# A change to a kernel

A Trainium2 kernel in Tile. Each change is traced through the code before it is run; then its result is given, and at the end why.

## The inputs

From the reference program:

~~~python
D_MODEL = 1024
BATCH = 1
SEQ = 512
DEPTH = 2
CHUNK = 64
D_MIX = D_MODEL
GLA_DV = 96
GLA_DK = 48
GLA_WIDTH = 3 * D_MODEL // 8
GLA_HEADS = GLA_WIDTH // GLA_DV
GLA_KEY_WIDTH = GLA_HEADS * GLA_DK
GLA_GATE_RANK = 16
GLA_GATE_TAU = 16.0
CONV_WIDTH = D_MODEL // 4
CONV_KERNEL = 31
ATT_HEAD_DIM = 64
ATT_WIDTH = 3 * D_MODEL // 8
ATT_HEADS = ATT_WIDTH // ATT_HEAD_DIM
ATT_LEFT_CHUNKS = 8
ATT_BAND_CHUNKS = ATT_LEFT_CHUNKS + 1
ATT_BAND = ATT_BAND_CHUNKS * CHUNK
MAX_REL_DIST = 128
N_REL = 2 * MAX_REL_DIST + 1
D_FF = 4 * D_MODEL
EPS = 1e-6
NEG_INF = -1e30
IN_SIZES = (
    GLA_KEY_WIDTH,
    GLA_KEY_WIDTH,
    GLA_WIDTH,
    GLA_WIDTH,
    GLA_GATE_RANK,
    2 * CONV_WIDTH,
    ATT_WIDTH,
    ATT_WIDTH,
    ATT_WIDTH,
)
D_IN = int(sum(IN_SIZES))
IN_SPLITS = [int(s) for s in np.cumsum(IN_SIZES)[:-1]]
kernel_name = "hybrid_gla_conformer_chunkattn_encoder"
_first_inputs = setup_inputs
_narrow_inputs = setup_inputs
~~~

The reference program's inputs, by name, type and shape:

~~~text
x: float32 [1, 512, 1024]
norm_mix: float32 [2, 1024]
w_in: float32 [2, 1024, 2832]
w_gla_gate: float32 [2, 16, 192]
b_gla_gate: float32 [2, 192]
gla_norm: float32 [2, 384]
w_dw: float32 [2, 31, 256]
b_dw: float32 [2, 256]
conv_ln_g: float32 [2, 256]
conv_ln_b: float32 [2, 256]
rel_bias: float32 [2, 6, 257]
w_out: float32 [2, 1024, 1024]
norm_ffn: float32 [2, 1024]
w_up: float32 [2, 1024, 4096]
w_down: float32 [2, 4096, 1024]
norm_final: float32 [1024]
~~~

## The kernel

This version passes the check below.

~~~python
from contextlib import ExitStack, nullcontext
import concourse.bass as bass
import concourse.tile as tile
from concourse import mybir
from concourse._compat import with_exitstack
F32 = mybir.dt.float32
F32R = mybir.dt.float32r
AF = mybir.ActivationFunctionType
ALU = mybir.AluOpType
AX = mybir.AxisListType
P = 128
DM = 1024
T = 512
NT = T // P
KT = DM // P
DEPTH = 2
CHUNK = 64
NCH = T // CHUNK
GH, GDK, GDV = 4, 48, 96
GP = 64
GTAU = 16.0
CW, CK = 256, 31
AH, AD = 6, 64
FF = 4 * DM
EPS = 1e-6
NEG = -1e30
MAXREL = 128
N_IN, N_UP = 9, 32
OUT_K = ((5, 6, 3, 4), (0, 1, 2, 7))
CHA = 192 + 288
CHB = 96 + 384
CHC = 384
NC3 = 3 * P
PAIRS0 = ((0, "vv"), (2, "pp"), (4, "pp"), (6, "pp"))
PAIRS1 = ((0, "v"), (1, "v"), (2, "pp"), (4, "vv"), (6, "pv"))
GRAIN = 2
SBUFS, RAWBUFS, HIBUFS = 61, 4, 4
PACE = (
    (0, 0, 0.2),
    (0, 0, 0.5),
    (0.25, 0, 0.4),
    (0.15, 0, 0.45),
    (0.3, 0.1, 0.55),
    (0.35, 0.4, 0.4),
    (0.4, 0.6, 0.8),
    (0.3, 0.35),
)
NWARM = 8
C_NM, C_NF, C_DW, C_BD, C_LG, C_LB, NCOL = 0, 8, 16, 78, 80, 82, 84
K_ID, K_TRI, K_IND, K_QS, NK = 0, 128, 256, 258, 259
@with_exitstack
def encoder_kernel(
    ctx: ExitStack,
    tc: tile.TileContext,
    xT: bass.AP,
    wc: bass.AP,
    wo: bass.AP,
    wm: bass.AP,
    wta: bass.AP,
    wtb: bass.AP,
    wtc: bass.AP,
    cols_d: bass.AP,
    wgate: bass.AP,
    gnorm: bass.AP,
    relx: bass.AP,
    nfin: bass.AP,
    consts: bass.AP,
    out: bass.AP,
):
    nc = tc.nc
    cp = ctx.enter_context(tc.tile_pool(name="cp", bufs=1))
    wp = ctx.enter_context(tc.tile_pool(name="wp", bufs=1))
    sp = ctx.enter_context(tc.tile_pool(name="sp", bufs=1))
    pp = ctx.enter_context(tc.tile_pool(name="pp", bufs=1, space=bass.MemoryType.PSUM))
    def s_tile(name, dt=F32):
        return sp.tile([P, T], dt, tag="s", bufs=SBUFS, name=name)
    def small(shape, name):
        return sp.tile(shape, F32, tag="sm", bufs=24, name=name)
    def mm_ps(name):
        return pp.tile([P, T], F32, tag="mm", bufs=3, name=name)
    def aux_ps(name):
        return pp.tile([P, T], F32, tag="aux", bufs=5, name=name)
    hT = [cp.tile([P, T], F32, name=f"hT{k}") for k in range(KT)]
    kc = cp.tile([P, NK], F32, name="kc")
    ones = cp.tile([P, P], F32, name="ones")
    ones_r = cp.tile([P, P], F32R, name="ones_r")
    tri_r = cp.tile([P, P], F32R, name="tri_r")
    nf = cp.tile([P, KT], F32, name="nf")
    eps = cp.tile([P, 1], F32, name="eps")
    ksp = [cp.tile([P, 2, GH, GP], F32, name=f"ksp{i}") for i in range(2)]
    hp = [cp.tile([P, CK - 1 + T], F32, name=f"hp{i}") for i in range(2)]
    ident = kc[:, K_ID : K_ID + P]
    tri = kc[:, K_TRI : K_TRI + P]
    ind = kc[:, K_IND : K_IND + 2]
    qsc = kc[:, K_QS : K_QS + 1]
    ahead = [False]
    def prep(src, n, name):
        raw = wp.tile([P, n], F32, tag="wraw", bufs=RAWBUFS, name=f"r_{name}")
        hi = wp.tile([P, n], F32R, tag="whi", bufs=HIBUFS, name=f"h_{name}")
        lo = wp.tile([P, n], F32R, tag="wlo", bufs=HIBUFS, name=f"l_{name}")
        with tc.high_priority() if ahead[0] else nullcontext():
            nc.sync.dma_start(out=raw, in_=src)
            nc.scalar.copy(out=hi, in_=raw)
            nc.vector.tensor_tensor(out=lo, in0=raw, in1=hi.bitcast(F32), op=ALU.subtract)
        return hi, lo
    def split(full, name):
        hi = s_tile(f"{name}h", F32R)
        lo = s_tile(f"{name}l", F32R)
        nc.scalar.copy(out=hi, in_=full)
        nc.vector.tensor_tensor(out=lo, in0=full, in1=hi.bitcast(F32), op=ALU.subtract)
        return hi, lo
    def spread(ps, w, full, name):
        hi, lo = split(full, name)
        nc.tensor.matmul(out=ps, lhsT=w, rhs=hi, start=True, stop=False)
        nc.tensor.matmul(out=ps, lhsT=w, rhs=lo, start=False, stop=True)
    def scaled_split(kt, gcol, name):
        hi = s_tile(f"{name}h", F32R)
        lo = s_tile(f"{name}l", F32R)
        nc.scalar.activation(out=hi, in_=hT[kt], func=AF.Copy, scale=gcol)
        nc.vector.scalar_tensor_tensor(
            out=lo, in0=hT[kt], scalar=gcol, in1=hi.bitcast(F32), op0=ALU.mult, op1=ALU.subtract
        )
        return hi, lo
    def add_square(kt, ss, name):
        if kt == 0:
            nc.scalar.activation(out=ss, in_=hT[kt], func=AF.Square)
        else:
            sq = s_tile(f"{name}sq")
            nc.scalar.activation(out=sq, in_=hT[kt], func=AF.Square)
            nc.vector.tensor_tensor(out=ss, in0=ss, in1=sq, op=ALU.add)
    def group(ps, w, x, kts, first, last, m=P, cols=slice(0, T)):
        hi, lo = w
        n = len(kts)
        for i, kt in enumerate(kts):
            xh, xl = (a[:, cols] for a in x[kt])
            sl = slice(i * m, (i + 1) * m)
            nc.tensor.matmul(out=ps, lhsT=hi[:, sl], rhs=xh, start=first and i == 0, stop=False)
            nc.tensor.matmul(out=ps, lhsT=hi[:, sl], rhs=xl, start=False, stop=False)
            nc.tensor.matmul(out=ps, lhsT=lo[:, sl], rhs=xh, start=False, stop=last and i == n - 1)
    def col_sums(src, name, w=ones):
        pc = aux_ps(f"{name}pc")
        for j in range(NT):
            nc.tensor.matmul(
                out=pc[:, j : j + 1], lhsT=src[:, j * P : (j + 1) * P], rhs=w[:, 0:1],
                start=True, stop=True,
            )
        return pc[:, 0:NT]
    def rsqrt(n, name, alloc=None, v=None, ps=None, scale=1.0):
        names = ("y", "t", "r") if ps is None else ("y", "t", "r", "v")
        y, t, r, *rest = (
            (alloc(f"{name}{i}") if alloc else small([P, n], f"{name}{i}"))[:, 0:n] for i in names
        )
        if v is None:
            v = rest[0]
            nc.scalar.activation(out=t, in_=ps, func=AF.Ln, scale=scale, bias=eps)
            nc.vector.tensor_scalar(
                out=v, in0=ps, scalar1=scale, scalar2=EPS, op0=ALU.mult, op1=ALU.add
            )
        else:
            nc.scalar.activation(out=t, in_=v, func=AF.Ln)
        nc.scalar.activation(out=y, in_=t, func=AF.Exp, scale=-0.5)
        nc.vector.scalar_tensor_tensor(out=r, in0=y, scalar=-0.5, in1=y, op0=ALU.mult, op1=ALU.mult)
        nc.vector.tensor_tensor(out=r, in0=r, in1=v, op=ALU.mult)
        nc.vector.scalar_tensor_tensor(out=r, in0=r, scalar=1.5, in1=y, op0=ALU.add, op1=ALU.mult)
        return r
    def bcast(c, name):
        dg = s_tile(f"{name}dg")
        for j in range(NT):
            nc.vector.tensor_scalar(
                out=dg[:, j * P : (j + 1) * P], in0=ident, scalar1=c[:, j : j + 1],
                scalar2=None, op0=ALU.mult,
            )
        pb = aux_ps(f"{name}pb")
        nc.tensor.matmul(out=pb, lhsT=ones, rhs=dg, start=True, stop=True)
        return pb
    def bcast_sb(c, name):
        pb = bcast(c, name)
        rb = s_tile(f"{name}rb")
        nc.scalar.copy(out=rb, in_=pb)
        return rb
    def log_sigmoid(z, n, name):
        t = s_tile(f"{name}t")
        nc.scalar.activation(out=t[:, :n], in_=z, func=AF.Abs)
        nc.scalar.activation(out=t[:, :n], in_=t[:, :n], func=AF.Exp, scale=-1.0)
        nc.scalar.activation(out=t[:, :n], in_=t[:, :n], func=AF.Ln, bias=1.0)
        ls = s_tile(f"{name}ls")
        nc.vector.scalar_tensor_tensor(
            out=ls[:, :n], in0=z, scalar=0.0, in1=t[:, :n], op0=ALU.min, op1=ALU.subtract
        )
        return ls
    def sigmoid(z, n, name):
        ls = log_sigmoid(z, n, name)
        nc.scalar.activation(out=ls[:, :n], in_=ls[:, :n], func=AF.Exp)
        return ls
    class Steps:
        def __init__(self, gen):
            self.gen, self.due = gen, 0.0
        def go(self, n):
            self.due += n
            while self.due >= 1.0:
                self.due -= 1.0
                next(self.gen, None)
        def finish(self):
            for _ in self.gen:
                pass
    def products_us(n):
        return n * T * 3 / 2400.0
    nc.scalar.preload_act_table_set("natural_log_exp_and_others")
    nc.vector.memset(ones, 1.0)
    nc.vector.memset(eps, EPS)
    nc.vector.tensor_copy(out=ones_r, in_=ones)
    warm = aux_ps("warm")
    for i in range(NWARM):
        nc.tensor.matmul(out=warm[:, 0:P], lhsT=ones, rhs=ones, start=i == 0, stop=i == NWARM - 1)
    for i in range(2):
        nc.gpsimd.memset(ksp[i], 0.0)
        nc.gpsimd.memset(hp[i][:, 0 : CK - 1], 0.0)
    halves = (slice(0, T // 2), slice(T // 2, T))
    def final_norm(ss, c):
        n = T // 2
        nm_ = f"nf{c.start}"
        sq = s_tile(f"{nm_}sq")
        nc.scalar.activation(out=sq[:, c], in_=hT[KT - 1][:, c], func=AF.Square)
        pb = aux_ps(f"{nm_}pb")
        nc.tensor.matmul(out=pb[:, 0:n], lhsT=ones, rhs=ss[:, c], start=True, stop=False)
        nc.tensor.matmul(out=pb[:, 0:n], lhsT=ones, rhs=sq[:, c], start=False, stop=True)
        return rsqrt(n, nm_, s_tile, ps=pb[:, 0:n], scale=1.0 / DM)
    def final_scale(r, c, pairs):
        n = T // 2
        nm_ = f"nf{c.start}"
        for m0, engines in pairs:
            k = len(engines)
            o = s_tile(f"{nm_}o{m0}")
            for i in range(k):
                m = m0 + i
                oi = o[:, i * n : (i + 1) * n]
                if engines[i] == "p":
                    hn = s_tile(f"{nm_}h{m}")
                    nc.scalar.activation(
                        out=hn[:, 0:n], in_=hT[m][:, c], func=AF.Copy, scale=nf[:, m : m + 1]
                    )
                    nc.gpsimd.tensor_tensor(out=oi, in0=hn[:, 0:n], in1=r, op=ALU.mult)
                else:
                    nc.vector.scalar_tensor_tensor(
                        out=oi, in0=hT[m][:, c], scalar=nf[:, m : m + 1], in1=r,
                        op0=ALU.mult, op1=ALU.mult,
                    )
            nc.sync.dma_start(
                out=out[m0 : m0 + k, :, c].rearrange("m p t -> p m t"),
                in_=o[:, 0 : k * n].rearrange("p (m t) -> p m t", t=n),
            )
    x = [None] * KT
    ss = None
    rf = []
    for l in range(DEPTH):
        cl = cp.tile([P, NCOL], F32, name=f"cl{l}")
        if l > 0:
            nc.sync.dma_start(out=cl, in_=cols_d[l])
        wg = cp.tile([P, GH * GP], F32, name=f"wg{l}")
        gn = cp.tile([P, GH * GDV], F32, name=f"gn{l}")
        if l == 0:
            ss = s_tile("ss0")
        def w_tile(i):
            return prep(wm[l, i], KT * P, f"w{l}_{i}")
        def in_group(i, alloc=mm_ps):
            w = w_tile(i)
            ps = alloc(f"in{l}_{i}")
            group(ps, w, x, range(KT), True, True)
            return ps
        def in_pieces(i, done, alloc=mm_ps):
            w = w_tile(i)
            ps = alloc(f"in{l}_{i}")
            for k in range(0, KT, GRAIN):
                wk = tuple(a[:, k * P : (k + GRAIN) * P] for a in w)
                group(ps, wk, x, range(k, k + GRAIN), k == 0, k + GRAIN == KT)
                if k + GRAIN < KT:
                    yield products_us(GRAIN)
            done(ps)
            yield products_us(GRAIN)
        psb = [mm_ps(f"cv{l}_{c}") for c in range(3)]
        k = 0
        for n in (1, 1, 2, 2, 2):
            if l == 0:
                for i in range(n):
                    nc.sync.dma_start(out=hT[k + i], in_=xT[k + i])
                if k == 0:
                    nc.sync.dma_start(out=cl, in_=cols_d[l])
            w = prep(wc[l, :, k * NC3 : (k + n) * NC3], n * NC3, f"wc{l}_{k}")
            for i in range(n):
                kt = k + i
                if l == 0:
                    x[kt] = scaled_split(kt, cl[:, C_NM + kt : C_NM + kt + 1], f"x0_{kt}")
                    add_square(kt, ss, f"s0_{kt}")
                for c in range(3):
                    wk = tuple(a[:, i * NC3 + c * P : i * NC3 + (c + 1) * P] for a in w)
                    group(psb[c], wk, x[kt : kt + 1], [0], kt == 0, kt == KT - 1)
            k += n
        if l == 0:
            nc.sync.dma_start(out=kc, in_=consts)
            nc.sync.dma_start(out=nf, in_=nfin)
            nc.vector.tensor_copy(out=tri_r, in_=tri)
        nc.sync.dma_start(out=wg, in_=wgate[l])
        nc.sync.dma_start(out=gn, in_=gnorm[l : l + 1, :].broadcast_to([P, GH * GDV]))
        rc = rsqrt(NT, f"n1_{l}", ps=col_sums(ss, f"n1_{l}"), scale=1.0 / DM)
        psb.append(in_group(0, aux_ps))
        ahead[0] = True
        rb = bcast_sb(rc, f"n1_{l}")
        sg = []
        for c in range(2):
            b_s = s_tile(f"cb{l}_{c}")
            nc.vector.tensor_tensor(out=b_s, in0=psb[c], in1=rb, op=ALU.mult)
            sg.append(sigmoid(b_s, T, f"cs{l}_{c}"))
        for c in range(2):
            psa = psb[2 + c]
            a_s = s_tile(f"ca{l}_{c}")
            nc.vector.tensor_tensor(out=a_s, in0=psa, in1=rb, op=ALU.mult)
            nc.vector.tensor_tensor(out=hp[c][:, CK - 1 :], in0=a_s, in1=sg[c], op=ALU.mult)
        mix = [None] * KT
        def conv_steps():
            acc = [s_tile(f"acc{l}_{c}") for c in range(2)]
            def weight(c, j):
                return cl[:, C_DW + c * CK + j : C_DW + c * CK + j + 1]
            def tap(c, j):
                nc.vector.scalar_tensor_tensor(
                    out=acc[c], in0=hp[c][:, j : j + T], scalar=weight(c, j), in1=acc[c],
                    op0=ALU.mult, op1=ALU.add,
                )
            for c in range(2):
                nc.scalar.activation(
                    out=acc[c], in_=hp[c][:, 0:T], func=AF.Identity, scale=weight(c, 0),
                    bias=cl[:, C_BD + c : C_BD + c + 1],
                )
            for j in range(1, CK):
                for c in range(2):
                    tap(c, j)
                yield True
            sm = s_tile(f"lns{l}")
            nc.vector.tensor_tensor(out=sm, in0=acc[0], in1=acc[1], op=ALU.add)
            pm = aux_ps(f"lnm{l}")
            spread(pm, ones_r, sm, f"lnm{l}")
            yield True
            sq = []
            for c in range(2):
                nc.vector.scalar_tensor_tensor(
                    out=acc[c], in0=pm, scalar=-1.0 / CW, in1=acc[c], op0=ALU.mult, op1=ALU.add
                )
                q = s_tile(f"lnq{l}_{c}")
                nc.scalar.activation(out=q, in_=acc[c], func=AF.Square)
                sq.append(q)
            nc.vector.tensor_tensor(out=sq[0], in0=sq[0], in1=sq[1], op=ALU.add)
            yield True
            pv = aux_ps(f"lnp{l}")
            spread(pv, ones_r, sq[0], f"lnv{l}")
            rr = rsqrt(T, f"ln{l}", s_tile, ps=pv, scale=1.0 / CW)
            yield True
            for c in range(2):
                z = acc[c]
                nc.vector.scalar_tensor_tensor(
                    out=z, in0=z, scalar=cl[:, C_LG + c : C_LG + c + 1], in1=rr,
                    op0=ALU.mult, op1=ALU.mult,
                )
                nc.vector.tensor_scalar(
                    out=z, in0=z, scalar1=cl[:, C_LB + c : C_LB + c + 1], scalar2=None, op0=ALU.add
                )
                s = sigmoid(z, T, f"sw{l}_{c}")
                nc.vector.tensor_tensor(out=s, in0=z, in1=s, op=ALU.mult)
                mix[3 + c] = split(s, f"mc{l}_{c}")
                yield True
        conv = Steps(conv_steps())
        v_s, av = [], []
        gates = [None] * NT
        qT = [None, None]
        gmx = []
        def gla_query(i, ps):
            q = s_tile(f"gq{l}_{i}")
            if i == 0:
                nc.gpsimd.memset(q[32:64], 1.0)
                parts = (slice(0, GDK), slice(64, P))
            else:
                parts = (slice(0, P),)
            with tc.high_priority():
                for pr in parts:
                    nc.vector.scalar_tensor_tensor(
                        out=q[pr], in0=ps[pr], scalar=qsc[pr], in1=rb[pr],
                        op0=ALU.mult, op1=ALU.mult,
                    )
            qT[i] = q
        def token_group(wt, n, name, evac):
            ws = [prep(wt[l, i], 2 * n, f"{name}{l}_{i}") for i in range(4)]
            for t in range(NT):
                ps = mm_ps(f"{name}{l}p{t}")
                ts = slice(t * P, (t + 1) * P)
                for kt in range(KT):
                    hi, lo = (a[:, (kt % 2) * n : (kt % 2 + 1) * n] for a in ws[kt // 2])
                    xh, xl = x[kt]
                    nc.tensor.matmul(out=ps[:, :n], lhsT=xh[:, ts], rhs=hi, start=kt == 0, stop=False)
                    nc.tensor.matmul(out=ps[:, :n], lhsT=xh[:, ts], rhs=lo, start=False, stop=False)
                    nc.tensor.matmul(out=ps[:, :n], lhsT=xl[:, ts], rhs=hi, start=False, stop=kt == KT - 1)
                    if kt == KT - 1:
                        evac(t, ps)
                    if (kt + 1) % GRAIN == 0:
                        yield products_us(GRAIN) * n / T
        def scaled(out, in_, t):
            with tc.high_priority():
                nc.scalar.activation(out=out, in_=in_, func=AF.Copy, scale=rc[:, t : t + 1])
        def evac_a(t, ps):
            scaled(
                ksp[t // 2][:, t % 2, :, 0:GDK], ps[:, 0:192].rearrange("p (h d) -> p h d", d=GDK), t
            )
            scaled(v_s[t][:, 0:288], ps[:, 192:480], t)
        def evac_b(t, ps):
            v_s.append(s_tile(f"gv{l}_{t}"))
            av.append(s_tile(f"av{l}_{t}"))
            scaled(v_s[t][:, 288:384], ps[:, 0:96], t)
            scaled(av[t][:, 0:384], ps[:, 96:480], t)
        def evac_c(t, ps):
            g = s_tile(f"gg{l}_{t}")
            scaled(g[:, 0:384], ps[:, 0:384], t)
            s = sigmoid(g[:, 0:384], 384, f"gs{l}_{t}")
            nc.gpsimd.tensor_tensor(out=s[:, 0:384], in0=s[:, 0:384], in1=g[:, 0:384], op=ALU.mult)
            gates[t] = s
        def gla_gates(kd, decs):
            ls = []
            for i in range(2):
                pz = aux_ps(f"gz{l}_{i}")
                for j in range(2):
                    t = 2 * i + j
                    nc.tensor.matmul(
                        out=pz[:, j * 256 : (j + 1) * 256], lhsT=qT[0][:, t * P : (t + 1) * P],
                        rhs=wg, start=True, stop=True,
                    )
                a = log_sigmoid(pz, T, f"gl{l}_{i}")
                px = aux_ps(f"gx{l}_{i}")
                spread(px, tri_r, a, f"gxs{l}_{i}")
                e = s_tile(f"ge{l}_{i}")
                nc.scalar.activation(out=e, in_=px, func=AF.Exp, scale=1.0 / GTAU)
                nc.vector.tensor_tensor(
                    out=e, in0=e, in1=ksp[i].rearrange("p a h d -> p (a h d)"), op=ALU.mult
                )
                kd.append(e)
                ls.append(a)
                yield True
            pe_ = aux_ps(f"gn{l}")
            for t in range(NT):
                if t == 2:
                    yield True
                for pr in range(2):
                    o0 = (t % 2) * 256 + pr * P
                    nc.tensor.matmul(
                        out=pe_[:, pr * NCH + 2 * t : pr * NCH + 2 * t + 2],
                        lhsT=ls[t // 2][:, o0 : o0 + P], rhs=ind, start=True, stop=True,
                    )
            dec = small([P, 2 * NCH], f"dec{l}")
            nc.scalar.activation(out=dec, in_=pe_[:, 0 : 2 * NCH], func=AF.Exp, scale=1.0 / GTAU)
            decs.append(dec)
            yield True
        def gla_states(kd, dec, o_s):
            def chunk_products(i):
                pk = [aux_ps(f"kv{l}_{i}_{h}") for h in range(2)]
                for t in (2 * i, 2 * i + 1):
                    for pr in range(2):
                        for h in range(2):
                            rows = slice(h * CHUNK, (h + 1) * CHUNK)
                            for hh in range(2):
                                hd = 2 * pr + hh
                                o0 = (t % 2) * 256 + hd * GP
                                c0 = (2 * (t % 2) + pr) * GDV
                                nc.tensor.matmul(
                                    out=pk[h][hh * GP : (hh + 1) * GP, c0 : c0 + GDV],
                                    lhsT=kd[i][rows, o0 : o0 + GP],
                                    rhs=v_s[t][rows, hd * GDV : (hd + 1) * GDV],
                                    start=True, stop=True,
                                )
                return pk
            prev = None
            for t in range(NT):
                if t % 2 == 0:
                    kvs = chunk_products(t // 2)
                    yield True
                sts = []
                for h in range(2):
                    n = 2 * t + h
                    pk = kvs[h]
                    c0 = 2 * (t % 2) * GDV
                    cur = sp.tile([P, 2 * GDV], F32, tag="st", bufs=4, name=f"st{l}_{n}")
                    if n == 0:
                        nc.vector.tensor_copy(out=cur, in_=pk[:, 0 : 2 * GDV])
                    else:
                        for pr in range(2):
                            cc = slice(pr * GDV, (pr + 1) * GDV)
                            nc.vector.scalar_tensor_tensor(
                                out=cur[:, cc], in0=prev[:, cc],
                                scalar=dec[:, pr * NCH + n : pr * NCH + n + 1],
                                in1=pk[:, c0 + pr * GDV : c0 + (pr + 1) * GDV],
                                op0=ALU.mult, op1=ALU.add,
                            )
                    prev = cur
                    sts.append(cur)
                o = s_tile(f"os{l}_{t}")
                ov = o[:, 0:384].rearrange("p (a b d) -> p a b d", b=2, d=GDV)
                pos = [aux_ps(f"go{l}_{t}_{hh}") for hh in range(2)]
                for pr in range(2):
                    for hh in range(2):
                        rr = slice(hh * GP, (hh + 1) * GP)
                        for h in range(2):
                            n = 2 * t + h
                            nc.tensor.matmul(
                                out=pos[hh][h * CHUNK : (h + 1) * CHUNK, pr * GDV : (pr + 1) * GDV],
                                lhsT=qT[pr][rr, n * CHUNK : (n + 1) * CHUNK],
                                rhs=sts[h][rr, pr * GDV : (pr + 1) * GDV], start=True, stop=True,
                            )
                for hh in range(2):
                    nc.scalar.copy(
                        out=ov[:, :, hh, :],
                        in_=pos[hh][:, 0 : 2 * GDV].rearrange("p (a d) -> p a d", d=GDV),
                    )
                o_s.append(o)
                yield True
                sq = s_tile(f"oq{l}_{t}")
                nc.scalar.activation(out=sq[:, 0:384], in_=o[:, 0:384], func=AF.Square)
                vs = small([P, GH], f"ov{l}_{t}")
                nc.vector.reduce_sum(
                    out=vs, in_=sq[:, 0:384].rearrange("p (h d) -> p h d", d=GDV), axis=AX.X
                )
                nc.vector.tensor_scalar(
                    out=vs, in0=vs, scalar1=1.0 / GDV, scalar2=EPS, op0=ALU.mult, op1=ALU.add
                )
                r = rsqrt(GH, f"on{l}_{t}", v=vs)
                for g in range(GH):
                    gc = slice(g * GDV, (g + 1) * GDV)
                    nc.vector.scalar_tensor_tensor(
                        out=o[:, gc], in0=o[:, gc], scalar=r[:, g : g + 1], in1=gn[:, gc],
                        op0=ALU.mult, op1=ALU.mult,
                    )
                yield True
        def gla_out(o_s, t):
            o = o_s[t]
            nc.vector.tensor_tensor(
                out=o[:, 0:384], in0=o[:, 0:384], in1=gates[t][:, 0:384], op=ALU.mult
            )
            pt = aux_ps(f"ot{l}_{t}")
            for f in range(3):
                nc.tensor.transpose(
                    out=pt[:, f * P : (f + 1) * P], in_=o[:, f * P : (f + 1) * P], identity=ident
                )
            ts = slice(t * P, (t + 1) * P)
            if t == 0:
                gmx.extend(
                    tuple(s_tile(f"gm{l}_{f}{i}", F32R) for i in range(2)) for f in range(3)
                )
            for f, (hi, lo) in enumerate(gmx):
                src = pt[:, f * P : (f + 1) * P]
                nc.scalar.copy(out=hi[:, ts], in_=src)
                nc.vector.tensor_tensor(
                    out=lo[:, ts], in0=src, in1=hi.bitcast(F32)[:, ts], op=ALU.subtract
                )
        biases = [[] for _ in range(3)]
        def load_bias(pr):
            for s in range(2):
                h = 2 * pr + s
                b = s_tile(f"ab{l}_{h}")
                nc.sync.dma_start(out=b, in_=relx[l, h])
                nc.gpsimd.memset(b[0:CHUNK, T - CHUNK : T], NEG)
                biases[pr].append(b)
        def att_evac(pr, i, ps):
            name = f"{l}_{pr}_{i}"
            s = s_tile(f"aq{name}")
            with tc.high_priority():
                nc.vector.scalar_tensor_tensor(
                    out=s, in0=ps, scalar=AD ** -0.5 if i == 0 else 1.0, in1=rb,
                    op0=ALU.mult, op1=ALU.mult,
                )
            qk[pr].append(split(s, f"qk{name}"))
        def att_pair(pr, qk):
            (qh, ql), (kh, kl) = qk
            pos = []
            bias = biases[pr]
            probs, pts, shared = {}, {}, {}
            def room(kind, i, s):
                key = (kind, "b" if i == 1 else (s, i // 3))
                if key not in shared:
                    shared[key] = s_tile(f"{kind}{l}_{2 * pr + s}_{i}")
                c0 = (0, 2 * P * s, P, 0)[i]
                return shared[key][:, c0 : c0 + (i + 1) * P]
            def scores(idx):
                pss = [aux_ps(f"sc{l}_{2 * pr + s}_{idx[0]}") for s in range(2)]
                for i in idx:
                    nk = max((i + 1) * P, 2 * P)
                    c0 = (i - idx[0]) * nk
                    qc = slice(i * P, (i + 1) * P)
                    for t, (q, k) in enumerate(((qh, kh), (ql, kh), (qh, kl))):
                        for s in range(2):
                            rows = slice(s * AD, (s + 1) * AD)
                            nc.tensor.matmul(
                                out=pss[s][:, c0 : c0 + nk], lhsT=q[rows, qc], rhs=k[rows, 0:nk],
                                start=t == 0, stop=t == 2,
                            )
                for i in idx:
                    for s in range(2):
                        softmax(i, s, pss[s][:, (i - idx[0]) * 2 * P :])
            def softmax(i, s, psc):
                n = (i + 1) * P
                nm_ = f"{l}_{2 * pr + s}_{i}"
                sn = room("sn", i, s)
                mx = small([P, 1], f"mx{nm_}")
                nc.vector.tensor_tensor_reduce(
                    out=sn[:, 0:n], in0=psc[:, 0:n], in1=bias[s][:, T - n : T], scale=-1.0,
                    scalar=3.0e38, op0=ALU.add, op1=ALU.min, accum_out=mx,
                )
                sm = small([P, 1], f"su{nm_}")
                nc.scalar.activation(
                    out=sn[:, 0:n], in_=sn[:, 0:n], func=AF.Exp, scale=-1.0, bias=mx, accum_out=sm
                )
                ri = small([P, 1], f"ri{nm_}")
                nc.vector.reciprocal(out=ri, in_=sm)
                nc.scalar.activation(out=sn[:, 0:n], in_=sn[:, 0:n], func=AF.Copy, scale=ri)
                probs[i, s] = sn
            def turn(i, s):
                n = (i + 1) * P
                nm_ = f"{l}_{2 * pr + s}_{i}"
                sn = probs[i, s]
                pt = aux_ps(f"pt{nm_}")
                for j in range(i + 1):
                    nc.tensor.transpose(
                        out=pt[:, j * P : (j + 1) * P], in_=sn[:, j * P : (j + 1) * P], identity=ident
                    )
                p_ = room("ps", i, s)
                nc.scalar.copy(out=p_[:, 0:n], in_=pt[:, 0:n])
                pts[i, s] = p_
            def values(i):
                for j in range(i + 1):
                    for s in range(2):
                        h = 2 * pr + s
                        nc.tensor.matmul(
                            out=pos[0][s * AD : (s + 1) * AD, i * P : (i + 1) * P],
                            lhsT=av[j][:, h * AD : (h + 1) * AD],
                            rhs=pts[i, s][:, j * P : (j + 1) * P],
                            start=j == 0, stop=j == i,
                        )
            def turns(*idx):
                for i in idx:
                    for s in range(2):
                        turn(i, s)
            def attended(*idx):
                if not pos:
                    pos.append(aux_ps(f"ao{l}_{pr}"))
                for i in idx:
                    values(i)
            for step, *idx in (
                (scores, (0, 1)), (scores, (2,)), (turns, 0, 1), (scores, (3,)), (turns, 2),
                (attended, 0, 1), (turns, 3), (attended, 2, 3),
            ):
                step(*idx)
                yield True
            mix[5 + pr] = split(pos[0], f"ma{l}_{pr}")
        qk = [[] for _ in range(3)]
        o_s = []
        def qk_into(pr):
            load_bias(pr)
            for i in range(2):
                yield from in_pieces(
                    3 + 2 * pr + i, lambda ps: att_evac(pr, i, ps), aux_ps if pr == 0 else mm_ps
                )
        def gla_queries():
            for i in range(2):
                yield from in_pieces(1 + i, lambda ps: gla_query(i, ps))
        def att_steps():
            for pr in range(3):
                yield from att_pair(pr, qk[pr])
        def gla_steps():
            kd, decs = [], []
            yield from gla_gates(kd, decs)
            yield from gla_states(kd, decs[0], o_s)
            for t in range(NT):
                gla_out(o_s, t)
                yield True
            for f in range(3):
                mix[f] = gmx[f]
        x2 = [None] * KT
        ss = s_tile(f"ss2_{l}")
        def out_proj(part):
            n = KT // 2
            for m in range(KT):
                if m % 2 == 0:
                    w2 = prep(wo[l, part, m // 2], 2 * n * P, f"wo{l}_{part}_{m}")
                w = tuple(a[:, (m % 2) * n * P : (m % 2 + 1) * n * P] for a in w2)
                ps = mm_ps(f"op{l}_{part}_{m}")
                for i in range(0, n, GRAIN):
                    wk = tuple(a[:, i * P : (i + GRAIN) * P] for a in w)
                    group(ps, wk, mix, OUT_K[part][i : i + GRAIN], i == 0, i + GRAIN == n)
                    if i + GRAIN < n:
                        yield products_us(GRAIN)
                with tc.high_priority():
                    nc.vector.tensor_tensor(out=hT[m], in0=hT[m], in1=ps, op=ALU.add)
                if part == 1:
                    x2[m] = scaled_split(m, cl[:, C_NF + m : C_NF + m + 1], f"x2{l}_{m}")
                    add_square(m, ss, f"s2{l}_{m}")
                yield products_us(GRAIN)
        att, gla = Steps(att_steps()), Steps(gla_steps())
        for units, rates in (
            (qk_into(0), PACE[0]),
            (token_group(wtb, CHB, "tb", evac_b), PACE[1]),
            (qk_into(1), PACE[2]),
            (gla_queries(), PACE[3]),
            (token_group(wta, CHA, "ta", evac_a), PACE[4]),
            (qk_into(2), PACE[5]),
            (token_group(wtc, CHC, "tc", evac_c), PACE[6]),
        ):
            for us in units:
                for s, n in zip((att, gla, conv), rates):
                    s.go(n * us)
        conv.finish()
        for us in out_proj(0):
            for s, n in zip((att, gla), PACE[7]):
                s.go(n * us)
        att.finish()
        gla.finish()
        for r in out_proj(1):
            pass
        r2b = None
        ssn = s_tile(f"ss1_{l + 1}")
        xn = [None] * KT
        last = l == DEPTH - 1
        if not last:
            cln = cp.tile([P, KT], F32, name=f"cln{l}")
            nc.sync.dma_start(out=cln, in_=cols_d[l + 1, :, C_NM : C_NM + KT])
        for half in range(2):
            hh = []
            for i in range(N_UP // 2):
                f = half * (N_UP // 2) + i
                w = w_tile(N_IN + f)
                ps = mm_ps(f"up{l}_{f}")
                group(ps, w, x2, range(KT), True, True)
                if half == 0 and i == 0:
                    pv = aux_ps(f"n2p{l}")
                    spread(pv, ones_r, ss, f"n2s{l}")
                    v, y, r2b = (s_tile(f"n2{i}{l}") for i in ("v", "y", "r"))
                    nc.vector.tensor_scalar(
                        out=v, in0=pv, scalar1=1.0 / DM, scalar2=EPS, op0=ALU.mult, op1=ALU.add
                    )
                    nc.scalar.activation(out=y, in_=pv, func=AF.Ln, scale=1.0 / DM, bias=eps)
                    nc.scalar.activation(out=y, in_=y, func=AF.Exp, scale=-1.0)
                    nc.vector.scalar_tensor_tensor(
                        out=r2b, in0=v, scalar=-1.0, in1=y, op0=ALU.mult, op1=ALU.mult
                    )
                    nc.vector.scalar_tensor_tensor(
                        out=r2b, in0=r2b, scalar=2.0, in1=y, op0=ALU.add, op1=ALU.mult
                    )
                r = s_tile(f"ur{l}_{f}")
                nc.scalar.activation(out=r, in_=ps, func=AF.Relu)
                nc.scalar.activation(out=r, in_=r, func=AF.Square)
                hi = s_tile(f"uh{l}_{f}", F32R)
                lo = s_tile(f"ul{l}_{f}", F32R)
                nc.vector.tensor_copy(out=hi, in_=r)
                nc.vector.tensor_tensor(out=lo, in0=r, in1=hi.bitcast(F32), op=ALU.subtract)
                hh.append((hi, lo))
            for m in range(KT):
                ws = [w_tile(N_IN + N_UP + m * 4 + half * 2 + q) for q in range(2)]
                ends = last and half == 1 and m == KT - 1
                for c in halves if ends else (slice(0, T),):
                    ps = mm_ps(f"dn{l}_{half}_{m}_{c.start}")
                    for q in range(2):
                        group(ps[:, c], ws[q], hh[q * KT : (q + 1) * KT], range(KT), q == 0, q == 1, cols=c)
                    t = s_tile(f"dt{l}_{half}_{m}_{c.start}")
                    nc.vector.tensor_tensor(out=t[:, c], in0=ps[:, c], in1=r2b[:, c], op=ALU.mult)
                    nc.vector.tensor_tensor(out=hT[m][:, c], in0=hT[m][:, c], in1=t[:, c], op=ALU.add)
                    if ends:
                        rf.append((final_norm(ssn, c), c))
                        if c.start == 0:
                            final_scale(*rf[0], PAIRS0)
                if half == 1 and not ends:
                    add_square(m, ssn, f"s1{l + 1}_{m}")
                    if not last:
                        xn[m] = scaled_split(m, cln[:, m : m + 1], f"x{l + 1}_{m}")
        x, ss = xn, ssn
    final_scale(*rf[1], PAIRS1)
def _layout(a):
    import numpy as np
    f = np.float32
    def arr(n):
        return np.asarray(a[n])
    def tall(w):
        return w.reshape(-1, P, w.shape[1]).transpose(1, 0, 2).reshape(P, -1)
    def pad_heads(w):
        o = np.zeros(w.shape[:-1] + (GH, GP), f)
        o[..., :GDK] = w.reshape(w.shape[:-1] + (GH, GDK))
        return o.reshape(w.shape[:-1] + (GH * GP,))
    w_in, w_out, w_up, w_down = arr("w_in"), arr("w_out"), arr("w_up"), arr("w_down")
    gq, gk, gv, gg, glr, cu, aq, ak, av = 0, 192, 384, 768, 1152, 1168, 1680, 2064, 2448
    wm = np.empty((DEPTH, N_IN + 2 * N_UP, P, KT * P), f)
    wo = np.empty((DEPTH, 2, KT // 2, P, KT * P), f)
    wc = np.empty((DEPTH, P, KT * NC3), f)
    wta = np.empty((DEPTH, 4, P, 2 * CHA), f)
    wtb = np.empty((DEPTH, 4, P, 2 * CHB), f)
    wtc = np.empty((DEPTH, 4, P, 2 * CHC), f)
    cols = np.empty((DEPTH, P, NCOL), f)
    wgate = np.zeros((DEPTH, P, GH * GP), f)
    wgl, bgl = arr("w_gla_gate"), arr("b_gla_gate")
    for l in range(DEPTH):
        w = w_in[l]
        qp = pad_heads(w[:, gq : gq + 192])
        qa = qp[:, 0:P].copy()
        qa[:, 112:128] = w[:, glr : glr + 16]
        c3 = np.concatenate([w[:, cu + o : cu + o + P] for o in (256, 384, 0)], axis=1)
        wc[l] = c3.reshape(KT, P, NC3).transpose(1, 0, 2).reshape(P, KT * NC3)
        tiles = [w[:, cu + P : cu + 2 * P], qa, qp[:, P : 2 * P]]
        for p in range(AH // 2):
            tiles += [w[:, aq + p * P : aq + (p + 1) * P], w[:, ak + p * P : ak + (p + 1) * P]]
        w6 = w_out[l].reshape(KT, P, KT // 2, 2, P)
        for part, ks in enumerate(OUT_K):
            wo[l, part] = w6[list(ks)].transpose(2, 1, 3, 0, 4).reshape(KT // 2, P, KT * P)
        tiles += [w_up[l][:, m * P : (m + 1) * P] for m in range(N_UP)]
        tiles += [
            w_down[l][q * DM : (q + 1) * DM, m * P : (m + 1) * P] for m in range(KT) for q in range(4)
        ]
        for i, t in enumerate(tiles):
            wm[l, i] = tall(t)
        def wide(c):
            return c.reshape(4, 2, P, c.shape[1]).transpose(0, 2, 1, 3).reshape(4, P, -1)
        wta[l] = wide(np.concatenate([w[:, gk : gk + 192], w[:, gv : gv + 288]], axis=1))
        wtb[l] = wide(np.concatenate([w[:, gv + 288 : gv + 384], w[:, av : av + 384]], axis=1))
        wtc[l] = wide(w[:, gg : gg + 384])
        cols[l, :, C_NM : C_NM + 8] = arr("norm_mix")[l].reshape(8, P).T
        cols[l, :, C_NF : C_NF + 8] = arr("norm_ffn")[l].reshape(8, P).T
        cols[l, :, C_DW : C_DW + 62] = (
            arr("w_dw")[l].reshape(CK, 2, P).transpose(2, 1, 0).reshape(P, 2 * CK)
        )
        for c, n in ((C_BD, "b_dw"), (C_LG, "conv_ln_g"), (C_LB, "conv_ln_b")):
            cols[l, :, c : c + 2] = arr(n)[l].reshape(2, P).T
        wgate[l, 112:128] = pad_heads(wgl[l])
        wgate[l, GDK] = pad_heads(bgl[l])
    dist = np.arange(P)[:, None] + (T - P) - np.arange(T)[None, :]
    relx = arr("rel_bias")[:, :, np.clip(dist, -MAXREL, MAXREL) + MAXREL]
    i = np.arange(P)
    consts = np.zeros((P, NK), f)
    consts[:, K_ID : K_ID + P] = i[:, None] == i[None, :]
    consts[:, K_TRI : K_TRI + P] = (i[:, None] > i[None, :]) & (
        i[:, None] // CHUNK == i[None, :] // CHUNK
    )
    consts[:, K_IND : K_IND + 2] = i[:, None] // CHUNK == np.arange(2)[None, :]
    consts[:, K_QS] = np.where(i < 112, GDK ** -0.5, 1.0)
    return {
        "xT": np.ascontiguousarray(arr("x")[0].T).reshape(KT, P, T),
        "wc": wc,
        "wo": wo,
        "wm": wm,
        "wta": wta,
        "wtb": wtb,
        "wtc": wtc,
        "cols": cols,
        "wgate": wgate,
        "gnorm": arr("gla_norm"),
        "relx": np.ascontiguousarray(relx),
        "nfin": np.ascontiguousarray(arr("norm_final").reshape(8, P).T),
        "consts": consts,
    }
def kernel(**inputs):
    import numpy as np
    import concourse.bacc as bacc
    from concourse.bass_utils import run_bass_kernel_spmd
    nc = bacc.Bacc("TRN2", target_bir_lowering=False, num_devices=1)
    arrays, args = {}, []
    for name, a in _layout(inputs).items():
        a = np.ascontiguousarray(a)
        arrays[f"in_{name}"] = a
        args.append(
            nc.dram_tensor(f"in_{name}", a.shape, mybir.dt.from_np(a.dtype), kind="ExternalInput").ap()
        )
    o = nc.dram_tensor("out_y", (KT, P, T), F32, kind="ExternalOutput").ap()
    with tile.TileContext(nc) as tc:
        encoder_kernel(tc, *args, o)
    r = run_bass_kernel_spmd(nc, [arrays], core_ids=[0])
    y = np.asarray(r.results[0]["out_y"]).reshape(DM, T)
    return np.ascontiguousarray(y.T)[None]
~~~

## The check

Each version is built for the chip and then run in the instruction-level simulator with its race detector on. The run must end, and the outputs must be finite and agree with the reference within bounds. A version can fail by a data race, a semaphore race, a deadlock, NaN or inf, wrong values, a read of memory that it has not written, or a refusal by the build. The simulator fills memory that was never written with NaN and refuses most reads of bytes that still belong to an earlier tile. Tile gives a tile its slot at its first write; tiles of one tag take their slots in the order in which the code first writes them, while other ready work may be reordered; a deadlock over slots is found when the kernel is built.

## Change 1, to the kernel above

~~~diff
--- before.py
+++ after.py
@@ -34,7 +34,7 @@
 PAIRS0 = ((0, "vv"), (2, "pp"), (4, "pp"), (6, "pp"))
 PAIRS1 = ((0, "v"), (1, "v"), (2, "pp"), (4, "vv"), (6, "pv"))
 GRAIN = 2
-SBUFS, RAWBUFS, HIBUFS = 61, 4, 4
+SBUFS, RAWBUFS, HIBUFS = 73, 2, 2
 PACE = (
     (0, 0, 0.2),
     (0, 0, 0.5),
~~~

### Trace

1. The diff has one hunk and one line. `SBUFS` goes 61 to 73, so tag "s" in pool `sp` (via `s_tile`) has 12 more slots. `RAWBUFS` goes 4 to 2, so tag "wraw" in `wp` has 2 slots. `HIBUFS` goes 4 to 2, so tags "whi" and "wlo" have 2 slots each. No PSUM tag, shape or index is altered.

2. Does the space still fit? An "s" tile is 512 fp32, 2048 bytes per partition. Twelve more take 24576 bytes. The widest `prep` has n = `KT * P` = 1024, 4096 bytes. Six slots leave (two in each of three tags), which frees 6 * 4096 = 24576 bytes. The net change is exactly zero, so SBUF use equals that of the passing version.

3. Does the larger "s" rotation cause harm? More slots only delay reuse. Every `s_tile` reader still reads what its own tile wrote, and no code relies on a slot address. Nothing here fails.

4. Is "wraw" at 2 enough? The readers of `raw` are `nc.scalar.copy(out=hi, in_=raw)` and the subtract into `lo`, both inside the same `prep`. A raw slot is freed once its own hi and lo have been written. So "wraw" holds nothing for long by itself, but it does depend on "whi" and "wlo" being available.

5. How many hi/lo pairs must live at once in the opening loop? `w = prep(wc[...])` is followed by the `group` calls that read it, then k advances. Piece 3 waits for the matmuls of piece 1, which come earlier and need nothing later. One pair at a time is needed, and two slots suffice. `in_group` and `in_pieces` likewise hold one pair.

6. `out_proj` calls `prep` at even m and reads that pair for m and m+1, so one pair is needed. The up loop needs one. The down loop has `ws = [w_tile(...) for q in range(2)]`, so in the order written it holds two pairs together, which two slots just allow. With `ends`, both column halves read the same two pairs, and still no third is requested before them.

7. `token_group` has `ws = [prep(wt[l, i], 2 * n, ...) for i in range(4)]`. Four pairs are first written ahead of the token loop. The loop picks `ws[kt // 2]` for every t in 0..3. The first such call is "tb" in layer 0, with n = 480. Take ws[0] and ws[1] as occupying both "whi" slots, once earlier pairs have retired. ws[2].hi then needs the slot of ws[0].hi.

8. When is ws[0] released? Its accessors are the matmuls at kt = 0 and 1 for t = 0, 1, 2 and 3. The last is t = 3, kt = 1, which reads `hi` in the second product and the third.

9. Could the scheduler run all those readers first, since other ready work may be reordered? At t = 0, kt = 0..3 run from ws[0] and ws[1], writing `ps` tb0p0. At kt = 4, `ws[2]` is needed and is unavailable. Moving on, t = 1 and t = 2 can run kt = 0..3 into tb0p1 and tb0p2. Those are three tiles of tag "mm", and `mm_ps` has bufs=3.

10. Tile tb0p3 is the fourth. Its first write, t = 3 kt = 0, needs a "mm" slot freed by tb0p0 at the earliest. tb0p0 is released only after `evac(t, ps)` at kt == KT - 1, whose products read ws[2] and ws[3]. Earlier "mm" tiles do not help, because only three slots exist and the three preceding tiles of the tag are this group's own.

11. The cycle is therefore closed: ws[2].hi waits for release of ws[0].hi. That waits for the t = 3 matmul, which waits for the slot of tb0p0. That slot waits for its kt = 4 product, which reads ws[2].hi. "wlo" makes the same cycle through `rhs=lo`. If an in-order walk is taken instead, it stops sooner, at t = 0 kt = 4.

12. Does interleaved work or `tc.high_priority()` break it? Steps of `att`, `gla` and `conv` read none of ws[0..3]. Priority changes which ready instruction goes first, while the third pair's write is not ready at all. `evac_b` scales a finished `ps` and cannot free it early.

13. Weighing: space is unchanged and the other weight users fit in two slots. The "tb" group in layer 0 needs four live pairs and gets two, with three PSUM tiles barring the only reordering that could help. This holds on every schedule and would surface at slot allocation during the build, before any value is computed. No race or unwritten read is met earlier. The forecast is a deadlock over slots.

Verdict before the run: it deadlocks (chance of passing: 2 in 100).

### Result

The version deadlocked.

~~~text
DeadlockException: Deadlock detected!
Tile h_tb0_2_460 (needed by I-463, InstTensorCopy from kernel.py::103) is waiting for a slot of tag 'whi' of pool 'wp' (bufs=2); all of that tag's slots are held by h_tb0_0_448, h_tb0_1_454.
Tile r_w0_5_611 (needed by I-614, InstDMACopy from kernel.py::102) is waiting for a slot of tag 'wraw' of pool 'wp' (bufs=2); all of that tag's slots are held by r_tb0_2_459, r_tb0_3_465.
Tile tb0p3_572 (needed by I-573, InstMatmult from kernel.py::396) is waiting for a slot of tag 'mm' of pool 'pp' (bufs=3); all of that tag's slots are held by tb0p0_471, tb0p1_504, tb0p2_537.
If the tiles on a line above must be live at the same time, raise bufs= for their tag or give some of them another tag.
  line 870, in kernel: with tile.TileContext(nc) as tc:
~~~

## Why change 1 failed

Another version passed the same check. Against the failing version:

~~~diff
--- before.py
+++ after.py
@@ -34,7 +34,7 @@
 PAIRS0 = ((0, "vv"), (2, "pp"), (4, "pp"), (6, "pp"))
 PAIRS1 = ((0, "v"), (1, "v"), (2, "pp"), (4, "vv"), (6, "pv"))
 GRAIN = 2
-SBUFS, RAWBUFS, HIBUFS = 73, 2, 2
+SBUFS, RAWBUFS, HIBUFS = 65, 2, 4
 PACE = (
     (0, 0, 0.2),
     (0, 0, 0.5),
~~~

`HIBUFS = 2` gives tags "whi" and "wlo" two slots each, but `token_group` builds `ws` from four `prep` calls and reads `ws[kt // 2]` for each of its four t. The message shows the first such group, "tb" in layer 0. `h_tb0_2_460` waits for "whi", held by `h_tb0_0_448` and `h_tb0_1_454`. Those two are still to be read at t = 3, where `tb0p3_572` waits for a "mm" slot. The three "mm" slots are held by `tb0p0_471`, `tb0p1_504` and `tb0p2_537`, and each of these needs products from the third and fourth pairs before `evac` can free it. That closes the circle. The "wraw" line is a consequence: `r_tb0_2_459` and `r_tb0_3_465` are loaded but cannot be drained into hi and lo, so `r_w0_5_611` waits behind them.

The deciding rule, that tiles live together need as many slots in their tag, is in the message. The repair's `HIBUFS = 4` restores one slot per pair and cures the fault. `RAWBUFS` stays 2 and passes, since a raw tile is done once its hi and lo are written. `SBUFS` 73 to 65 pays for the space: 8 * 2048 = 16384 bytes against four more slots of 4096.

On a chip. The build stops while the instructions are being ordered, so no program exists and nothing reaches a chip.

The trace in hindsight. The forecast was right, and by the true cause. Steps 7 to 11 decided it: four pairs in two slots, then the fourth "mm" tile barred by the first three. The message names exactly those tiles. Recounted: 12 * 2048 = 24576 and 6 * 4096 = 24576, so step 2's net of zero holds. Step 8 has one slip: `hi` is read in the first product and the third, while the second has `rhs=lo`. The release point at t = 3, kt = 1 and the cycle are unaffected. Step 4 treated "wraw" as dependent on hi and lo, which the message's second line bears out, and the passing version with `RAWBUFS` 2 confirms that count is enough there. Step 6's claim that the down loop runs with exactly two pairs was not run, as the build stopped in "tb". No step rested on left-out lines.

To carry over. When a change lowers the `bufs` of a tag, look for a list that collects several tiles of it before a loop reads them all repeatedly, and check that the accumulators' tag cannot let every early reader finish first.
